# A change to a kernel

A Trainium2 kernel in Tile. Each change is traced through the code before it is run; then its result is given, and at the end why.

## The inputs

From the reference program:

~~~python
D_MODEL = 1024
BATCH = 1
SEQ = 512
DEPTH = 1
RET_HEADS = 8
RET_DK = 64
RET_DV = 128
DN_HEADS = 8
DN_DK = 128
DN_DV = 128
CHUNK = 128
SHORT_CONV = 4
FFN_CONV = 3
D_FF = 2816
ROPE_BASE = 10000.0
EPS = 1e-6
GN_EPS = 1e-5
RET_QK = RET_HEADS * RET_DK
RET_V = RET_HEADS * RET_DV
DN_QK = DN_HEADS * DN_DK
DN_V = DN_HEADS * DN_DV
SPLITS = (RET_QK, RET_QK, RET_V, RET_V, DN_QK, DN_QK, DN_V, DN_V, DN_HEADS, DN_HEADS, D_MODEL, D_MODEL)
D_IN = sum(SPLITS)
DN_CONV_CH = 2 * DN_QK + DN_V
kernel_name = "retention_gated_deltanet_convffn_hybrid"
_drawn_inputs = setup_inputs
def setup_inputs(seed: int = 0) -> dict:
    key = jax.random.key(seed)
    ks = jax.random.split(key, 20)
    f32 = jnp.float32
    nrm = lambda k, shape, s: jax.random.normal(k, shape, f32) * s
    dt = jnp.exp(jax.random.uniform(ks[6], (DEPTH, DN_HEADS), f32, np.log(1e-3), np.log(1e-1)))
    return {
        "x": jax.random.normal(ks[0], (BATCH, SEQ, D_MODEL), f32),
        "g_mix": 1.0 + nrm(ks[1], (DEPTH, D_MODEL), 0.05),
        "w_in": nrm(ks[2], (DEPTH, D_MODEL, D_IN), D_MODEL ** -0.5),
        "ret_norm_g": 1.0 + nrm(ks[3], (DEPTH, RET_V), 0.05),
        "dn_conv_w": nrm(ks[4], (DEPTH, SHORT_CONV, DN_CONV_CH), SHORT_CONV ** -0.5),
        "dn_a_log": jnp.log(jax.random.uniform(ks[5], (DEPTH, DN_HEADS), f32, 1.0, 16.0)),
        "dn_dt_bias": dt + jnp.log(-jnp.expm1(-dt)),
        "dn_norm_g": 1.0 + nrm(ks[7], (DEPTH, DN_DV), 0.05),
        "w_ret_br": nrm(ks[8], (DEPTH, RET_V, D_MODEL), RET_V ** -0.5),
        "w_dn_br": nrm(ks[9], (DEPTH, DN_V, D_MODEL), DN_V ** -0.5),
        "w_o": nrm(ks[10], (DEPTH, D_MODEL, D_MODEL), D_MODEL ** -0.5),
        "g_ffn": 1.0 + nrm(ks[11], (DEPTH, D_MODEL), 0.05),
        "w_up": nrm(ks[12], (DEPTH, D_MODEL, 2 * D_FF), D_MODEL ** -0.5),
        "ffn_conv_w": nrm(ks[13], (DEPTH, FFN_CONV, 2 * D_FF), FFN_CONV ** -0.5),
        "ffn_conv_b": nrm(ks[14], (DEPTH, 2 * D_FF), 0.01),
        "w_down": nrm(ks[15], (DEPTH, D_FF, D_MODEL), D_FF ** -0.5),
        "g_final": 1.0 + nrm(ks[16], (D_MODEL,), 0.05),
    }
def setup_inputs(seed=0):
    import zlib
    import numpy as np
    out = dict(_drawn_inputs(seed))
    spreads = {}
    factors = {'ret_norm_g': 3.634, 'dn_norm_g': 3.374, 'ffn_conv_b': 8.0}
    for name, (base, spread) in spreads.items():
        noise = np.random.default_rng([zlib.crc32(name.encode()), seed]).standard_normal(out[name].shape)
        drawn = base * np.exp(spread * noise) if base else spread * noise
        out[name] = __import__('jax').numpy.asarray(drawn.astype(out[name].dtype))
    for name, factor in factors.items():
        out[name] = (out[name] * factor).astype(out[name].dtype)
    return out
~~~

## The kernel

This version passes the check below. Parts that the changes do not touch are left out, as marked.

~~~python
import heapq
import math
from contextlib import ExitStack
import numpy as np
import concourse.bacc as bacc
import concourse.bass as bass
import concourse.tile as tile
from concourse import bass_utils, mybir
F32 = mybir.dt.float32
F32R = mybir.dt.float32r
AF = mybir.ActivationFunctionType
ALU = mybir.AluOpType
PSUM = bass.MemoryType.PSUM
DRAM = bass.MemoryType.DRAM
P = 128
T = 512
D = 1024
NT = T // P
KT = D // P
H = 8
RDK = 64
DFF = 2816
NF = DFF // P
EPS = 1e-6
GN_EPS = 1e-5
DK_SCALE = 128 ** -0.5
RQ, RK, RV, RG, DQ, DK_, DV_, DZ, DB, GR, GD = (
    0, 512, 1024, 2048, 3072, 4096, 5120, 6144, 7168, 7184, 8208)
# ... lines 29 to 38 stand in the diff
        for h in range(4 * g, 4 * g + 4):
            b += [("c", "w_in", o + h * P) for o in (DK_, DQ, DV_)]
        if g == 0:
            for o in (RQ, RK, RV, RV + 512):
# ... lines 43 to 60 stand in the diff
        self.clock = 0.0
        self.free = {}
        self.tasks = []
        self.n = 0
        self.now = None
        self.done = None
    def issue(self, engine, us):
        at = self.clock if self.now is None else self.now
        self.done = self.free[engine] = max(self.free.get(engine, 0.0), at) + us
    def product(self, us):
        self.clock += us
        self.done = self.clock
    def spawn(self, gen, after=0.0):
        self.n += 1
        heapq.heappush(self.tasks, ((self.clock if self.now is None else self.now) + after, self.n, gen))
    def poll(self):
        while self.tasks and self.tasks[0][0] <= self.clock:
            at, _, gen = heapq.heappop(self.tasks)
            self.now, self.done = at, None
            try:
                more = next(gen) or 0.0
                at = (at if self.done is None else self.done + self.HOP) + more
                self.n += 1
                heapq.heappush(self.tasks, (at, self.n, gen))
            except StopIteration:
                pass
            self.now = None
    def hold(self, cond):
        while not cond():
            self.clock = max(self.clock, self.tasks[0][0])
            self.poll()
# ... lines 92 to 94 left out
        self.order, self.name, self.engine, self.cost = order, name, engine, cost
# ... lines 96 to 109 left out
        self.order, self.engine = order, engine
    def matmul(self, out, lhsT, rhs, start, stop, **kw):
        m = max(lhsT.shape[-1], out.shape[-1])
        if lhsT.dtype == F32R:
            self.order.product(max(256, out.shape[-1]) / 2400)
        else:
            self.order.product(max(2 * m, 4 * out.shape[-1], 64) / 2400)
        self.engine.matmul(out, lhsT, rhs, start=start, stop=stop, **kw)
    def transpose(self, out, in_, identity):
        self.order.product(0.108)
        self.engine.transpose(out, in_, identity)
def body(nc, tc, ctx, io):
    sp = nc.sync
    order = Order()
    spawn, poll, hold = order.spawn, order.poll, order.hold
    vec = Engine(order, "vec", nc.vector, lambda n: 0.08 + 0.00104 * n)
# ... lines 126 to 129 left out
    heap = ctx.enter_context(tc.tile_pool(name="heap", bufs=1))
    wp = ctx.enter_context(tc.tile_pool(name="wp", bufs=1))
    mini = ctx.enter_context(tc.tile_pool(name="mini", bufs=1))
    psp = ctx.enter_context(tc.tile_pool(name="psp", bufs=8, space=PSUM))
    dram = ctx.enter_context(tc.tile_pool(name="dram", bufs=1, space=DRAM))
    mix = ExitStack()
    small = mix.enter_context(tc.tile_pool(name="small", bufs=1))
    late = []
    HEAP, HEAP2, RAWB, WB = 64, 17, 2, 4
    def S(name, dt=F32):
        return heap.tile([P, T], dt, name=name, tag="s", bufs=HEAP)
    def S2(name, dt=F32):
        return late[0].tile([P, T], dt, name=name, tag="s2", bufs=HEAP2)
    def s4(name, n=4, bufs=16):
        return mini.tile([P, n], F32, name=name, tag=f"n{n}", bufs=bufs)
    def PS(name):
        return psp.tile([P, T], F32, name=name, tag="ps")
    def v3(ap, n=4):
        return ap.rearrange("p (n f) -> p n f", n=n)
    def bc(ap, f=P):
        return ap.unsqueeze(2).to_broadcast([ap.shape[0], ap.shape[1], f])
    def ck(n, f=P):
# ... lines 152 to 182 stand in the diff
            return
# ... lines 184 to 190 stand in the diff
        yield
        lo = wp.tile([P, n], F32R, name="wlo", tag="wlo", bufs=WB)
# ... lines 193 to 198 stand in the diff
        count["take"] += 1
        assert BLOCKS[i][0] == kind
        hold(lambda: i in ready)
        hi, lo = ready.pop(i)
        n = 8 if kind == "c" else hi.shape[1] // 512
        return v3(hi, n), v3(lo, n)
    def used():
        spawn(weights(), 0.1)
    def mm3(ps, whi, wlo, xhi, xlo, start, stop):
        pe.matmul(ps, whi, xhi, start=start, stop=False)
        pe.matmul(ps, whi, xlo, start=False, stop=False)
        pe.matmul(ps, wlo, xhi, start=False, stop=stop)
    def dense_c(x, name):
        whi, wlo = take("c")
        ps = PS(name)
        for k in range(KT):
            mm3(ps, whi[:, k], wlo[:, k], x[0][k], x[1][k], k == 0, k == KT - 1)
            poll()
        used()
        return ps
    def dense_c_halves(x, names, ready_half, first=None):
        ws, pss = [], [PS(n) for n in names]
        for hf in range(2):
            c = ck(hf, 256)
            for i, ps in enumerate(pss):
                if hf == 0:
                    ws.append(take("c"))
                for k in range(KT):
                    hold(lambda: ready_half(hf, k))
                    if first and i == 0:
                        first(hf, k)
                    mm3(ps[:, c], ws[i][0][:, k], ws[i][1][:, k], x[0][k][:, c], x[1][k][:, c], k == 0, k == KT - 1)
                    poll()
                if hf:
                    used()
        return pss
    def dense_r(pss, x, k0=0, nb=4, last=KT, done=None, groups=(range(NT),), tail=1):
        blocks = {}
        parts = [ps if isinstance(ps, list) else [(slice(0, T), ps)] for ps in pss]
        def block(i, ts, part=None):
# ... lines 239 to 251 stand in the diff
                block(i, ts)
                if ts is groups[-1]:
                    used()
            for t in ts:
# ... lines 256 to 264 stand in the diff
    ident = cst[:, C_ID:C_ID + P]
    umask = cst[:, C_U:C_U + P]
    ones = const.tile([P, P], F32, name="ones")
    vec.memset(ones, 1.0)
    mhalf = const.tile([P, 4], F32, name="mhalf")
    vec.memset(mhalf, -0.5)
    def rsqrt(out, ms):
        pool.tensor_tensor(out, ms, mhalf[:, :out.shape[1]], ALU.pow)
    def load_rows(src, n, S=S):
        g = [S(f"{n}{i}") for i in range(2)]
        for i in range(2):
            sp.dma_start(g[i], src[ck(i, T)].partition_broadcast(P))
        return g
    def row_scale(ssq, out):
        r = s4("rs", 1)
        vec.scalar_tensor_tensor(r, ssq[:, :1], EPS, ssq[:, 1:], ALU.add, ALU.add)
        yield
        rsqrt(out, r)
    def half_ssq(ssq, i, half, junk):
        if i == 0:
            act.activation(junk, half, AF.Square, scale=1.0 / 32.0, accum_out=ssq[:, i:i + 1])
        else:
            vec.scalar_tensor_tensor(junk, half, 1.0 / 1024.0, half, ALU.mult, ALU.mult, accum_out=ssq[:, i:i + 1])
    def split(dst_hi, dst_lo, src, scale=None):
        if scale is None:
            act.copy(dst_hi, src)
            yield
            vec.tensor_tensor(dst_lo, src, dst_hi.bitcast(F32), ALU.subtract)
        else:
            act.activation(dst_hi, src, AF.Identity, scale=scale)
            yield
            vec.scalar_tensor_tensor(dst_lo, src, scale, dst_hi.bitcast(F32), ALU.mult, ALU.subtract)
    def transpose4(src, name):
        pt = PS(name)
        for n in range(NT):
            pe.transpose(pt[:, ck(n)], src[:, ck(n)], ident)
        return pt
    xv = io["x"].rearrange("(t p) d -> t p d", p=P)
    x_in = [[S(f"x{t}{i}") for i in range(2)] for t in range(NT)]
    alog = const.tile([P, H], F32, name="alog")
    dtb = const.tile([P, H], F32, name="dtb")
    for t in range(NT):
        for i in range(2):
            sp.dma_start(x_in[t][i], xv[t, :, ck(i, T)])
        if t == 0:
# ... lines 310 to 316 stand in the diff
    sp.dma_start(cst2, io["cst"][:, 256:])
    xs_all = [None] * NT
    warm = PS("warm")
    for _ in range(16):
        pe.matmul(warm[:, :P], ones, ones, start=True, stop=True)
    order.clock = 0.0
    def norm_in(t):
        xs = [S(f"xs{t}{i}") for i in range(2)]
        ssq = s4("ssqx", 2)
# ... lines 326 to 328 left out
        rr = s4("rr", 1)
        yield from row_scale(ssq, rr)
        yield
        vec.tensor_scalar(xs[0], x_in[t][0], rr, None, ALU.mult)
        if t < 2:
            act.activation(xs[1], x_in[t][1], AF.Identity, scale=rr)
        else:
            pool.tensor_scalar(xs[1], x_in[t][1], rr, None, ALU.mult)
        xs_all[t] = xs
    for t in range(NT):
        spawn(norm_in(t), (3.4, 4.9, 11.0, 12.6)[t])
    ba_hi = const.tile([P, 8 * 16], F32R, name="ba_hi")
    ba_lo = const.tile([P, 8 * 16], F32R, name="ba_lo")
    spawn(split(ba_hi, ba_lo, prm[:, P_BA:P_BA + P]), 5.5)
    ba_hi, ba_lo = v3(ba_hi, 8), v3(ba_lo, 8)
    for i in range(WB):
        spawn(weights(), (7.0, 13.0, 17.0, 21.0)[i])
    uhi = [S(f"uhi{k}", F32R) for k in range(KT)]
# ... lines 347 to 352 stand in the diff
    def u_half(hf):
        while not (xs_all[2 * hf] and xs_all[2 * hf + 1]):
            yield 0.1
        yield 0.5
        for k2 in range(KT // 2):
            pt = PS("pt")
            for kk in range(2):
                k = 2 * k2 + kk
                for t in range(2):
                    pe.transpose(pt[:, ck(2 * kk + t)], xs_all[2 * hf + t][k // 4][:, ck(k % 4)], ident)
            for kk in range(2):
                spawn(u_split(hf, 2 * k2 + kk, pt[:, ck(kk, 256)]), 0.1)
            yield -0.2
    for hf in range(2):
        spawn(u_half(hf), (4.0, 8.0)[hf])
# ... lines 368 to 448 left out
    def decay_tile(h):
# ... lines 450 to 454 left out
        act.activation(gb, gb, AF.Exp, scale=-1.0)
        yield
        em[h] = gb
    def conv_silu(ps, ci, name):
        w = prm[:, P_CW + 4 * ci:P_CW + 4 * ci + 4]
        acc = S(name)
        act.activation(acc, ps, AF.Identity, scale=w[:, 3:4])
        yield
        for j in (2, 1, 0):
            s = 3 - j
            vec.scalar_tensor_tensor(acc[:, s:], ps[:, :T - s], w[:, j:j + 1], acc[:, s:], ALU.mult, ALU.add)
# ... lines 466 to 470 left out
    NS = GH * NT
    NP = 4 * NS
    tts = [small.tile([P, NT, P], F32, name=f"tt{i}") for i in range(GH)]
    tas = [small.tile([P, NT, 64], F32, name=f"ta{i}") for i in range(2)]
    def clear():
        for tl in tts + tas:
# ... lines 477 to 482 stand in the diff
    heads = [dict(h=h, got=set()) for h in range(H)]
    def k_front(hd, ps):
        h = hd["h"]
        kT = hd["kT"] = yield from conv_silu(ps, 8 + h, f"k{h}")
        yield PW
        pkt = transpose4(kT, "pkt")
        pkk = PS("pkk")
# ... lines 490 to 492 left out
        A = hd["A"] = S(f"A{h}")
        ktok = hd["ktok"] = S(f"ktok{h}")
        ssk = s4("ssk")
        for n in range(NT):
            act.activation(A[:, ck(n)], pkt[:, ck(n)], AF.Square, accum_out=ssk[:, n:n + 1])
        while "G" not in have:
            yield 0.3
        for n in range(NT):
            act.activation(ktok[:, ck(n)], pkt[:, ck(n)], AF.Identity, scale=ekd[:, h, n:n + 1])
        yield -0.9
        vec.tensor_scalar(ssk, ssk, EPS, None, ALU.add)
        rk = s4("rk")
# ... lines 505 to 507 left out
        while h not in em:
# ... lines 509 to 593 left out
    def solve_up(hd, i):
        tt, ta, A = tts[i], tas[i % 2], v3(hd["A"])
# ... lines 596 to 636 left out
    doT = {}
    def scan(hd, i):
# ... lines 639 to 683 left out
        pt = transpose4(o, "pot")
        yield
        d = S(f"doT{h}")
        act.activation(d, pt, AF.Identity, scale=prm[:, P_DG:P_DG + 1])
        doT[h] = d
# ... lines 689 to 709 left out
    def rq_front(t, _, ps):
        x = rotary(ps, t, "qrot")
        yield PW
        pt = transpose4(x, "prqT")
# ... lines 714 to 717 left out
    def rk_front(t, _, ps):
        x = rotary(ps, t, f"krot{t}")
        yield PW
        pt = transpose4(x, "prkT")
# ... lines 722 to 725 left out
    def rv_front(c):
        def done(t, _, ps):
# ... lines 728 to 732 left out
    roT = {}
# ... lines 734 to 742 left out
        for sT, ps in zip(sTs, pss):
# ... lines 744 to 771 left out
        for e, po in enumerate(pos):
            spawn(ret_norm(2 * hp + e, po))
    def ret_norm(h, po):
# ... lines 775 to 780 left out
        rr, var = s4("rgn"), s4("rvar")
# ... lines 782 to 789 left out
        pt = transpose4(ro, "proT")
        yield
        d = S(f"roT{h}")
        act.activation(d, pt, AF.Identity, scale=prm[:, P_RG + h:P_RG + h + 1])
        roT[h] = d
    def ret_back():
        while any(a is None for a in (*rqT, *rkT, *(b for a in rv for b in a))):
            yield 0.3
        for hp in range(4):
            sTs = yield from ret_scores(hp)
            yield from ret_state(hp)
            spawn(ret_out(hp, sTs))
            yield 8.0
    pba = PS("pba")
    def ba_part(hf, k):
        c = ck(hf, 256)
        mm3(pba[:16, c], ba_hi[:, k], ba_lo[:, k], uhi[k][:, c], ulo[k][:, c], k == 0, k == KT - 1)
        if hf and k == KT - 1:
            spawn(decays(pba), 0.2)
    spawn(decay_tiles(range(GH)))
    def dn_front(g):
        for hd in heads[g * GH:(g + 1) * GH]:
            fronts = (k_front, q_front, v_front)
            names = ("pk", "pq", "pv")
            if hd["h"] == 0:
                pss = dense_c_halves(u, names[:2], lambda hf, k: (hf, k) in u_ready, ba_part)
                for f, ps in zip(fronts, pss):
                    spawn(f(hd, ps))
                fronts, names = fronts[2:], names[2:]
            for f, n in zip(fronts, names):
                spawn(f(hd, dense_c(u, n)))
        spawn(solve(g))
    dn_front(0)
# ... lines 823 to 873 stand in the diff
            sp.dma_start(h1[t][i], xv[t, :, ck(i, T)])
    u2hi = [S(f"u2hi{k}", F32R) for k in range(KT)]
    u2lo = [S(f"u2lo{k}", F32R) for k in range(KT)]
    ssqs = [s4("ssq1", 2) for _ in range(NT)]
    def o_done(i):
        def done(t, _, ps):
            vec.tensor_tensor(h1[t][i], ps, h1[t][i], ALU.add)
            yield
            junk = S("junk")
            half_ssq(ssqs[t], i, h1[t][i], junk)
            if i == 0:
                return
            yield
            rr = s4("rr", 1)
            yield from row_scale(ssqs[t], rr)
            yield
            for i2 in range(2):
                xs = S("hs")
                vec.tensor_scalar(xs, h1[t][i2], rr, None, ALU.mult)
                spawn(u2_out(t, i2, xs), 0.6 * (i2 + 1))
        return done
    u2_ready = set()
    def u2_out(t, k4, xs):
        pt = transpose4(xs, "pt")
        yield
        for kk in range(4):
            k = 4 * k4 + kk
            spawn(u2_split(t, k, pt[:, ck(kk)]))
    def u2_split(t, k, ps):
# ... lines 903 to 909 stand in the diff
        acc = S2("acc")
        act.activation(acc, ps, AF.Identity, scale=w[:, 2:3], bias=prm[:, P_FB + ci:P_FB + ci + 1])
        yield
        for j in (1, 0):
            s = 2 - j
# ... lines 915 to 943 stand in the diff
        gate[j] = a
        yield
    def ffn_b(j, ps):
        b = yield from ffn_conv(ps, NF + j)
        while j not in gate:
# ... lines 949 to 962 stand in the diff
    pss = dense_c_halves(u2, ("pa", "pb", "pa"), u2_half)
    spawn(ffn_a(0, pss[0]))
    spawn(ffn_b(0, pss[1]))
    spawn(ffn_a(1, pss[2]))
    spawn(ffn_b(1, dense_c(u2, "pb")))
    for j in range(2, NF):
        spawn(ffn_a(j, dense_c(u2, "pa")))
        spawn(ffn_b(j, dense_c(u2, "pb")))
    gfin = load_rows(io["g_final"], "gfin")
    ov = io["out"].rearrange("(t p) d -> t p d", p=P)
    ssqf = [s4("ssqf", 3) for _ in range(NT)]
    hg = {}
    sumf = [None] * NT
    at = [0]
    def operands():
        for p, (_, name) in enumerate(PRODUCTS):
            if name == "B11":
                continue
            while at[0] < p - 1:
                yield 0.5
            for k in range(NK):
                while (name, k) not in act_raw:
# ... lines 985 to 988 left out
    def into(t, i, ps, op, c=slice(0, T), last=False):
        hh, n = h1[t][i], i + (c.start > 0)
        vec.tensor_tensor(hh[:, c], hh[:, c], ps, op)
        yield
        if not last:
            return
        if (t, i) not in hg:
            hg[t, i] = S(f"hg{t}{i}")
        g = hg[t, i]
        junk = S("junk")
        act.activation(junk[:, c], hh[:, c], AF.Square, scale=1.0 / 32.0, accum_out=ssqf[t][:, n:n + 1])
        vec.tensor_tensor(g[:, c], hh[:, c], gfin[i][:, c], ALU.mult)
        yield
        sm = s4("sm", 1)
        if sumf[t] is None:
            vec.tensor_scalar(sm, ssqf[t][:, n:n + 1], EPS, None, ALU.add)
        else:
            vec.tensor_tensor(sm, sumf[t], ssqf[t][:, n:n + 1], ALU.add)
        sumf[t] = sm
        done[t] += c.stop - c.start
        if done[t] < D:
            return
        yield
        rr = s4("rr", 1)
        rsqrt(rr, sm)
        yield
        o = hg[t, 1 - i]
        act.activation(o, o, AF.Identity, scale=rr)
        vec.tensor_scalar(g, g, rr, None, ALU.mult)
# ... lines 1018 to 1079 stand in the diff
    idx = np.arange(P, dtype=f8)
    c = np.zeros((P, C_N), np.float32)
    c[:, C_ID:C_ID + P] = np.eye(P)
    c[:, C_U:C_U + P] = idx[:, None] <= idx[None, :]
    gamma = 1.0 - 2.0 ** (-5.0 - np.arange(H, dtype=f8))
    qd = gamma[:, None] ** (idx[None, :] + 1.0) * RDK ** -0.5
# ... lines 1086 to 1089 left out
    c[:, C_VD:C_VD + H] = gamma[None, :] ** -(idx[:, None] + 1.0)
    inv = (np.float32(10000.0) ** (-np.arange(0, RDK, 2, dtype=np.float32) / np.float32(RDK))).astype(np.float32)
    ang = (np.arange(T, dtype=np.float32)[:, None] * inv[None, :]).astype(f8)
    cos = np.concatenate([np.cos(ang)] * 2, 1).reshape(NT, P, RDK).transpose(1, 0, 2)
    sin = np.concatenate([-np.sin(ang), np.sin(ang)], 1).reshape(NT, P, RDK).transpose(1, 0, 2)
    c[:, C_RC:C_RC + 256] = cos.reshape(P, 256)
# ... lines 1096 to 1112 stand in the diff
    p[:, P_GF:P_GF + 8] = g_ffn.reshape(KT, P).T
    p[:, P_CW:P_CW + 96] = dn_conv_w.T.reshape(24, P, 4).transpose(1, 0, 2).reshape(P, 96)
    p[:, P_RG:P_RG + 8] = ret_norm_g.reshape(8, P).T
    p[:, P_DG] = dn_norm_g
    p[:, P_FW:P_FW + 132] = ffn_conv_w.T.reshape(44, P, 3).transpose(1, 0, 2).reshape(P, 132)
    p[:, P_FB:P_FB + 44] = ffn_conv_b.reshape(44, P).T
    p[:, P_BA:P_BA + P] = w_in[:, DB:DB + 16].reshape(KT, P, 16).transpose(1, 0, 2).reshape(P, P)
    return p
def kernel(**inputs):
    a = {k: np.asarray(v) for k, v in inputs.items()}
    ws = {k: a[k][0] for k in ("w_in", "w_dn_br", "w_ret_br", "w_o", "w_up", "w_down")}
# ... lines 1124 to 1130 stand in the diff
        "g_final": np.ascontiguousarray(a["g_final"]),
        "dn_a_log": np.ascontiguousarray(a["dn_a_log"][0]),
        "dn_dt_bias": np.ascontiguousarray(a["dn_dt_bias"][0]),
    }
    nc = bacc.Bacc("TRN2", target_bir_lowering=False, num_devices=1, dynamic_dma_scratch_size=1024)
    io = {k: nc.dram_tensor(k, v.shape, F32, kind="ExternalInput").ap() for k, v in arrays.items()}
    io["out"] = nc.dram_tensor("out", (T, D), F32, kind="ExternalOutput").ap()
    with tile.TileContext(nc) as tc:
        with ExitStack() as ctx:
            et = mybir.EngineType
            ctx.enter_context(tc.manual_schedule(engines={et.PE, et.Activation, et.DVE, et.Pool}))
            body(nc, tc, ctx, io)
    r = bass_utils.run_bass_kernel_spmd(nc, [arrays], core_ids=[0])
    return r.results[0]["out"].reshape(1, T, D)
~~~

## The check

Each version is built for the chip and then run in the instruction-level simulator with its race detector on. The run must end, and the outputs must be finite and agree with the reference within bounds. A version can fail by a data race, a semaphore race, a deadlock, NaN or inf, wrong values, a read of memory that it has not written, or a refusal by the build. The simulator fills memory that was never written with NaN and refuses most reads of bytes that still belong to an earlier tile. Tile gives a tile its slot at its first write; tiles of one tag take their slots in the order in which the code first writes them, while other ready work may be reordered; a deadlock over slots is found when the kernel is built.

## Change 1, to the kernel above

~~~diff
--- before.py
+++ after.py
@@ -29,10 +29,15 @@
 P_CW, P_RG, P_DG, P_FW, P_FB, P_BA, P_GM, P_GF, P_N = 0, 96, 104, 105, 237, 281, 409, 417, 425
 C_ID, C_U, C_QD, C_VD, C_GC, C_RC, C_RS, C_N = 0, 128, 256, 768, 776, 780, 1036, 1292
 NK = NF // 2
-KW = NK * 512
+HK = KT // 2
+DOWN = 4
+INNER = (HK, HK, HK, HK, NK)
 PRODUCTS = (("w11", "B11"), ("w12", "B21"), ("s2", "T2"), ("s1", "T1"), ("s3", "T3"), ("s4", "B22"), ("w22", "T4"))
 WD = {"w11": 0, "w12": 1, "w21": 2, "w22": 3}
-SUMS = (("s1", "w21", "w22"), ("s2", "w11", "s1"), ("s4", "w12", "s2"), ("s3", "w11", "w21"))
+SUMS = (("s1", "w21", "w22"), ("s3", "w11", "w21"), ("s2", "w11", "s1"), ("s4", "w12", "s2"))
+def quarter_blocks(s):
+    n = INNER[s]
+    return [("q", s, name, i, min(2, n - 2 * i)) for name, _ in PRODUCTS for i in range((n + 1) // 2)]
 def weight_blocks():
     b = []
     for g in range(2):
@@ -43,18 +48,16 @@
                 b += [("r", "w_in", 2 * i, o) for i in range(4)]
     b += [("c", "w_in", RG + c * P) for c in range(8)]
     b += [("c", "w_in", DZ + c * P) for c in range(8)]
-    for c in range(8):
-        b += [("c", "w_in", GD + c * P), ("c", "w_in", GR + c * P),
-              ("c", "w_dn_br", c * P), ("c", "w_ret_br", c * P)]
+    for s in range(DOWN):
+        b += quarter_blocks(s)
     for o in (0, 512):
         b += [("r", "w_o", 2 * i, o) for i in range(4)]
     for j in range(NF):
         b += [("c", "w_up", j * P), ("c", "w_up", DFF + j * P)]
-    for name, _ in PRODUCTS:
-        b += [("d", name, i, min(2, NK - 2 * i)) for i in range((NK + 1) // 2)]
+    b += quarter_blocks(DOWN)
     return b
 BLOCKS = weight_blocks()
-NB = sum(b[0] != "d" for b in BLOCKS)
+PLAIN = [b for b in BLOCKS if b[0] != "q"]
 class Order:
     HOP = 0.3
     def __init__(self):
@@ -152,31 +155,39 @@
         return slice(n * f, (n + 1) * f)
     PW = 0.6
     raws, ready = {}, {}
-    count = dict(fetch=0, split=0, take=0)
+    count = dict(fetch=0, split=0, take=0, plain=0)
+    free = {"wraw": RAWB, "wraw2": 0}
     def fetch():
-        i = count["fetch"]
-        if i < len(BLOCKS):
+        while count["fetch"] < len(BLOCKS) and any(free.values()):
+            tag = "wraw" if free["wraw"] else "wraw2"
+            free[tag] -= 1
+            i = count["fetch"]
+            count["fetch"] += 1
             b = BLOCKS[i]
-            if b[0] == "d":
-                n, own = 512 * b[3], (i - NB) % 4 < 2
-                raws[i] = (wp if own else late[0]).tile([P, n], F32, name="wraw" if own else "wraw2",
-                                                        tag="wraw" if own else "wraw2", bufs=RAWB)
-                sp.dma_start(raws[i], quarter(b[1])[:, 1024 * b[2]:1024 * b[2] + n])
+            n = 512 * b[4] if b[0] == "q" else D
+            raw = (wp if tag == "wraw" else late[0]).tile([P, n], F32, name=tag, tag=tag, bufs=RAWB)
+            if b[0] == "q":
+                sp.dma_start(raw, quarter(b[1], b[2])[:, 1024 * b[3]:1024 * b[3] + n])
             else:
-                raws[i] = wp.tile([P, D], F32, name="wraw", tag="wraw", bufs=RAWB)
-                sp.dma_start(raws[i], io["w"][i])
-            count["fetch"] += 1
-    sums = {n: dram.tile([P, KW], F32, name=n) for n, _, _ in SUMS}
-    def quarter(name):
-        return io["wd"][WD[name]] if name in WD else sums[name]
-    def presum():
-        for n, a, b in SUMS:
-            for i in range(4):
-                c = ck(i, KW // 4)
-                nc.gpsimd.dma_start(sums[n][:, c], quarter(a)[:, c])
-                yield 6.0
-                nc.gpsimd.dma_start(sums[n][:, c], quarter(b)[:, c], accum_op=ALU.add)
-                yield 8.0
+                sp.dma_start(raw, io["w"][count["plain"]])
+                count["plain"] += 1
+            raws[i] = raw, tag
+    sums = {(s, n): dram.tile([P, 512 * INNER[s] + 64], F32, name=f"{n}_{s}") for s in range(5) for n, _, _ in SUMS}
+    def quarter(s, name):
+        if name not in WD:
+            return sums[s, name]
+        return (io["wd"] if s == DOWN else io["wm"][s])[WD[name]]
+    def presum(s, parts, gap):
+        n = 512 * INNER[s] // parts
+        for add in range(2):
+            for name, a, b in SUMS:
+                for i in range(parts):
+                    c = ck(i, n)
+                    if add:
+                        nc.gpsimd.dma_start(sums[s, name][:, c], quarter(s, b)[:, c], accum_op=ALU.add)
+                    else:
+                        nc.gpsimd.dma_start(sums[s, name][:, c], quarter(s, a)[:, c])
+                    yield gap
     def weights():
         i = count["split"]
         if i == len(BLOCKS):
@@ -184,7 +195,7 @@
         count["split"] += 1
         while i not in raws:
             yield 0.3
-        raw = raws.pop(i)
+        raw, tag = raws.pop(i)
         n = raw.shape[1]
         hi = wp.tile([P, n], F32R, name="whi", tag="whi", bufs=WB)
         act.copy(hi, raw)
@@ -193,6 +204,7 @@
         vec.tensor_tensor(lo, raw, hi.bitcast(F32), ALU.subtract)
         ready[i] = (hi, lo)
         yield
+        free[tag] += 1
         fetch()
     def take(kind):
         i = count["take"]
@@ -239,13 +251,12 @@
             if i not in blocks:
                 blocks[i] = take("r")
             whi, wlo = blocks[i]
-            hold(lambda: x[1][k0 + 2 * i + 1] is not None)
+            hold(lambda: all(x(k0 + 2 * i + kk, t) for t in ts for kk in range(2)))
             for t in ts:
                 for kk in range(2):
                     k = k0 + 2 * i + kk
                     for c, ps in parts[t] if part is None else (part,):
-                        mm3(ps, x[0][k][:, ck(t)], x[1][k][:, ck(t)], whi[:, kk, c], wlo[:, kk, c],
-                            k == 0, k == last - 1)
+                        mm3(ps, *x(k, t), whi[:, kk, c], wlo[:, kk, c], k == 0, k == last - 1)
                         poll()
         for ts in groups:
             for i in range(nb - tail):
@@ -256,9 +267,49 @@
                 for n, part in enumerate(parts[t]):
                     for i in range(nb - tail, nb):
                         block(i, (t,), part)
-                        if t == NT - 1 and n == len(parts[t]) - 1:
+                        if ts is groups[-1] and t == ts[-1] and n == len(parts[t]) - 1:
                             used()
                     spawn(done(t, *part))
+    def product(p, opnd, nk, accs, tail=0):
+        name = PRODUCTS[p][1]
+        nb = (nk + 1) // 2
+        blocks = {}
+        def block(i, t, c, ps, first):
+            if i not in blocks:
+                blocks[i] = take("q")
+            whi, wlo = blocks[i]
+            for kk in range(whi.shape[1]):
+                k = 2 * i + kk
+                hold(lambda: (name, k) in opnd)
+                xhi, xlo = (a[:, ck(t)] for a in opnd[name, k])
+                s0, s1 = first and k == 0, k == nk - 1
+                pe.matmul(ps, xhi, whi[:, kk, c], start=s0, stop=False, skip_group_check=True)
+                pe.matmul(ps, xlo, whi[:, kk, c], start=False, stop=False, skip_group_check=True)
+                pe.matmul(ps, xhi, wlo[:, kk, c], start=False, stop=s1, skip_group_check=True)
+                poll()
+        for i in range(nb - tail):
+            for t in range(2):
+                for c, ps, first, _ in accs[t]:
+                    block(i, t, c, ps, first)
+            used()
+        for t in range(2):
+            for n, (c, ps, first, then) in enumerate(accs[t]):
+                for i in range(nb - tail, nb):
+                    block(i, t, c, ps, first)
+                    if t == 1 and n == len(accs[1]) - 1:
+                        used()
+                spawn(then, 0.1 if tail else 0.1 + 0.7 * t)
+    def halves(a):
+        return a[:, ck(0, 256)], a[:, ck(1, 256)]
+    def combine(raw, k, nk, y, z):
+        b11, b12 = halves(raw[k])
+        b21, b22 = halves(raw[k + nk])
+        (t3, t1), (t2, t4) = halves(y), halves(z)
+        vec.tensor_tensor(t3, b22, b12, ALU.subtract)
+        vec.scalar_tensor_tensor(t2, t3, -1.0, b11, ALU.mult, ALU.subtract)
+        vec.tensor_tensor(t1, b11, b12, ALU.subtract)
+        vec.scalar_tensor_tensor(t4, t2, -1.0, b21, ALU.mult, ALU.subtract)
+    full = slice(0, T)
     cst = const.tile([P, 256], F32, name="cst")
     cst2 = small.tile([P, C_N - 256], F32, name="cst2")
     prm = const.tile([P, P_N], F32, name="prm")
@@ -310,7 +361,9 @@
             sp.dma_start(cst, io["cst"][:, :256])
         if t == 1:
             sp.dma_start(prm, io["prm"])
+            free["wraw"] = 1
             fetch()
+    free["wraw"] = 1
     fetch()
     sp.dma_start(alog, io["dn_a_log"].partition_broadcast(P))
     sp.dma_start(dtb, io["dn_dt_bias"].partition_broadcast(P))
@@ -347,6 +400,8 @@
     ulo = [S(f"ulo{k}", F32R) for k in range(KT)]
     u = (uhi, ulo)
     u_ready = set()
+    def u_tile(k, t):
+        return uhi[k][:, ck(t)], ulo[k][:, ck(t)]
     def u_split(hf, k, pt):
         yield from split(uhi[k][:, ck(hf, 256)], ulo[k][:, ck(hf, 256)], pt, prm[:, P_GM + k:P_GM + k + 1])
         u_ready.add((hf, k))
@@ -477,6 +532,10 @@
             pool.memset(tl, 0.0)
             yield 3.0
     spawn(clear(), 30.0)
+    def presums():
+        for s in range(DOWN):
+            yield from presum(s, 1, 9.5)
+    spawn(presums(), 40.0)
     a_dram = [dram.tile([4, GH, NT, 32, 32], F32, name=f"a_dram{g}") for g in range(2)]
     x_dram = [dram.tile([4, GH, NT, 32, 32], F32, name=f"x_dram{g}") for g in range(2)]
     R32 = [ck(b, 32) for b in range(4)]
@@ -823,51 +882,147 @@
     for front in (rq_front, rk_front, rv_front(0), rv_front(1)):
         if front is rk_front:
             spawn(decay_tiles(range(GH, H)), 65.0)
-        dense_r([PS("pr") for _ in range(NT)], u, done=front)
+        dense_r([PS("pr") for _ in range(NT)], u_tile, done=front)
     spawn(ret_back())
     dn_front(1)
-    dd, rr_ = ([None] * 8, [None] * 8), ([None] * 8, [None] * 8)
-    def gate_out(ps, c, src, x, name):
-        sz = S("sz")
+    dd, rr_, uu = ({} for _ in range(3))
+    u_opnd, d_opnd, r_opnd = ({} for _ in range(3))
+    sums_of = {}
+    def combine_c(raw, x, c):
+        y, z = S(f"{x}y{c}"), S(f"{x}z{c}")
+        combine(raw, c, HK, y, z)
+        sums_of[x, c] = y, z
+    def gate_out(ps, c, src, raw, x):
+        sz = S(f"{x}{c}")
         act.activation(sz, ps, AF.Silu)
         while c not in src:
             yield 0.3
         yield
         vec.tensor_tensor(sz, sz, src.pop(c), ALU.mult)
-        hi, lo = S(f"{name}h{c}", F32R), S(f"{name}l{c}", F32R)
-        yield
-        yield from split(hi, lo, sz)
-        x[0][c], x[1][c] = hi, lo
-    for src, x, name in ((roT, rr_, "rr"), (doT, dd, "dd")):
+        raw[c] = sz
+        yield
+    def u_raw():
+        for k in (0, 4, 1, 5, 2, 6, 3, 7):
+            uu[k] = S(f"ur{k}")
+            pool.tensor_tensor(uu[k], uhi[k].bitcast(F32), ulo[k].bitcast(F32), ALU.add)
+            yield 3.0
+            if k >= HK:
+                combine_c(uu, "u", k - HK)
+                yield 1.0
+    for k in range(HK):
+        for i, (j, t) in (("B11", (0, 0)), ("B21", (1, 0)), ("B22", (1, 1))):
+            u_opnd[i, k] = tuple(a[k + HK * j][:, ck(t, 256)] for a in u)
+    def parts_of(opnd, names, src):
+        hi, lo = S("oh", F32R), S("ol", F32R)
+        yield from split(hi, lo, src)
+        for (name, k), h, l in zip(names, halves(hi), halves(lo)):
+            opnd[name, k] = h, l
+    def part_of(opnd, name, k, src):
+        hi, lo = halves(S("o", F32R))
+        yield from split(hi, lo, src)
+        opnd[name, k] = hi, lo
+    now = [-1]
+    def operands_c(opnd, raw, x, gap, since):
+        if raw:
+            for c in range(HK):
+                while now[0] < since[0]:
+                    yield 0.5
+                spawn(part_of(opnd, "B11", c, raw[c][:, ck(0, 256)]))
+                yield gap
+            for c in range(HK):
+                while now[0] < since[1]:
+                    yield 0.5
+                spawn(parts_of(opnd, (("B21", c), ("B22", c)), raw[c + HK]))
+                combine_c(raw, x, c)
+                yield gap
+        for c in range(HK):
+            while (x, c) not in sums_of or now[0] < since[2]:
+                yield 0.5
+            spawn(parts_of(opnd, (("T2", c), ("T4", c)), sums_of[x, c][1]))
+            yield gap
+        for c in range(HK):
+            while now[0] < since[3]:
+                yield 0.5
+            spawn(parts_of(opnd, (("T3", c), ("T1", c)), sums_of[x, c][0]))
+            yield gap
+    for src, raw, x in ((roT, rr_, "r"), (doT, dd, "d")):
+        if x == "d":
+            spawn(u_raw(), 8.0)
         for c in range(8):
-            spawn(gate_out(dense_c(u, "pz"), c, src, x, name))
+            spawn(gate_out(dense_c(u, "pz"), c, src, raw, x))
     hold(lambda: not order.tasks)
     mix.close()
     late.append(ctx.enter_context(tc.tile_pool(name="heap2", bufs=1, reuse_waits="tile")))
-    m = ([None] * 8, [None] * 8)
-    def merge(c, sgs, pys):
-        for sg, py in zip(sgs, pys):
-            vec.tensor_tensor(sg, sg, py, ALU.mult)
-        vec.tensor_tensor(sgs[0], sgs[0], sgs[1], ALU.add)
-        hi, lo = S2(f"mh{c}", F32R), S2(f"ml{c}", F32R)
-        yield
-        yield from split(hi, lo, sgs[0])
-        m[0][c], m[1][c] = hi, lo
-    def sigmoid(sg, ps):
-        act.activation(sg, ps, AF.Sigmoid)
-        yield
-    for c in range(8):
-        sgs, pys = [], []
-        for _ in range(2):
-            ps = dense_c(u, "pgate")
-            sg = S2("sg")
-            spawn(sigmoid(sg, ps))
-            sgs.append(sg)
-        for x in (dd, rr_):
-            pys.append(dense_c(x, "py"))
-        spawn(merge(c, sgs, pys))
-    hold(lambda: not order.tasks)
-    spawn(presum())
+    free["wraw2"] = RAWB
+    fetch()
+    def all_operands():
+        yield from operands_c(u_opnd, None, "u", 1.2, (0, 0, 0, 0))
+        yield from operands_c(d_opnd, dd, "d", 2.0, (8, 9, 12, 13))
+        yield from operands_c(r_opnd, rr_, "r", 2.0, (16, 18, 20, 21))
+    spawn(all_operands())
+    mh, ml = {}, {}
+    gates = [{}, {}]
+    merged = {}
+    def m_tile(k, t):
+        i = k // HK
+        if (t, i) not in ml:
+            return None
+        return mh[t, i][:, ck(k % HK)], ml[t, i][:, ck(k % HK)]
+    def m_out(t, i, r):
+        yield 0.2
+        pt = transpose4(r, "pmt")
+        yield
+        hi, lo = S(f"mh{t}{i}", F32R), S(f"ml{t}{i}", F32R)
+        yield from split(hi, lo, pt)
+        mh[t, i], ml[t, i] = hi, lo
+    def gate_end(s, t, i, r, ps):
+        if ps is None:
+            act.activation(r, r, AF.Sigmoid)
+        else:
+            act.activation(r, ps, AF.Sigmoid, scale=-1.0)
+        gates[s][t, i] = r
+        yield
+    def branch_end(s, t, i, r, ps):
+        g = gates[s - 2].pop((t, i))
+        if ps is None:
+            vec.tensor_tensor(r, r, g, ALU.mult)
+        else:
+            vec.scalar_tensor_tensor(r, ps, -1.0, g, ALU.mult, ALU.mult)
+        if s == 2:
+            merged[t, i] = r
+            return
+        vec.tensor_tensor(r, r, merged.pop((t, i)), ALU.add)
+        yield
+        yield from m_out(t, i, r)
+    def matrix(s, opnd):
+        res = {}
+        end = branch_end if s >= 2 else gate_end
+        def copied(t, i, ps, sign=1.0):
+            r = res[t, i] = (S if s % 3 else S2)(f"res{s}")
+            act.activation(r, ps, AF.Identity, scale=sign)
+            yield
+        def ended(t, i, ps, op):
+            r = res.pop((t, i))
+            vec.tensor_tensor(r, r, ps, op)
+            yield
+            yield from end(s, t, i, r, None)
+        def only(t, i, ps):
+            yield from end(s, t, i, (S if s % 3 else S2)(f"res{s}"), ps)
+        def prod(p, accs, tail=0):
+            now[0] = len(PRODUCTS) * s + p
+            product(p, opnd, HK, accs, tail)
+        A, C = ([PS("py") for _ in range(2)] for _ in range(2))
+        prod(0, [[(full, A[t], True, copied(t, 0, A[t]))] for t in range(2)])
+        prod(1, [[(full, C[t], True, ended(t, 0, C[t], ALU.add))] for t in range(2)])
+        prod(2, [[(full, A[t], False, copied(2 + t, 0, A[t]))] for t in range(2)])
+        E = [PS("py") for _ in range(2)]
+        prod(3, [[(full, E[t], True, copied(2 + t, 1, E[t], -1.0))] for t in range(2)])
+        prod(4, [[(full, A[t], False, ended(2 + t, 1, A[t], ALU.subtract))] for t in range(2)])
+        prod(5, [[(full, E[t], False, ended(2 + t, 0, E[t], ALU.add))] for t in range(2)])
+        prod(6, [[(full, A[t], False, only(t, 1, A[t]))] for t in range(2)], tail=1)
+    for s, opnd in enumerate((u_opnd, u_opnd, d_opnd, r_opnd)):
+        matrix(s, opnd)
+    spawn(presum(DOWN, 4, 7.0))
     h1 = [[S(f"h1_{t}{i}") for i in range(2)] for t in range(NT)]
     for t in range(NT):
         for i in range(2):
@@ -903,7 +1058,7 @@
         yield from split(u2hi[k][:, ck(t)], u2lo[k][:, ck(t)], ps, prm[:, P_GF + k:P_GF + k + 1])
         u2_ready.add((t, k))
     for i in range(2):
-        dense_r([PS("po") for _ in range(NT)], m, done=o_done(i), groups=((0, 1), (2, 3)) if i else (range(NT),))
+        dense_r([PS("po") for _ in range(NT)], m_tile, done=o_done(i), groups=((0, 1), (2, 3)) if i else ((2, 3), (0, 1)))
     u2 = (u2hi, u2lo)
     def ffn_conv(ps, ci):
         w = prm[:, P_FW + 3 * ci:P_FW + 3 * ci + 3]
@@ -915,29 +1070,20 @@
             vec.scalar_tensor_tensor(acc[:, s:], ps[:, :T - s], w[:, j:j + 1], acc[:, s:], ALU.mult, ALU.add)
         yield
         return acc
-    act_raw, parts = {}, {}
+    f_raw, act_raw, parts = {}, {}, {}
     gate = {}
-    def pair(name, S=S):
-        t = S(name)
-        return t[:, ck(0, 256)], t[:, ck(1, 256)]
     def operand(name, k, src):
         x = S(f"{name}{k}", F32R)
         hi, lo = x[:, ck(0, 256)], x[:, ck(1, 256)]
         yield from split(hi, lo, src)
         parts[name, k] = hi, lo
-    def combine(k):
-        b11, b12 = act_raw["B11", k], act_raw["B12", k]
-        b21, b22 = act_raw["B21", k], act_raw["B22", k]
-        t3, t1 = pair(f"y{k}")
-        t2, t4 = pair(f"z{k}", S2 if k < 9 else S)
-        vec.tensor_tensor(t3, b22, b12, ALU.subtract)
-        vec.scalar_tensor_tensor(t2, t3, -1.0, b11, ALU.mult, ALU.subtract)
-        vec.tensor_tensor(t1, b11, b12, ALU.subtract)
-        vec.scalar_tensor_tensor(t4, t2, -1.0, b21, ALU.mult, ALU.subtract)
-        for n, t in (("T1", t1), ("T2", t2), ("T3", t3), ("T4", t4)):
-            act_raw[n, k] = t
-        for n in ("B11", "B12"):
-            del act_raw[n, k]
+    def combine_f(k):
+        y, z = S(f"y{k}"), (S2 if k < 9 else S)(f"z{k}")
+        combine(f_raw, k, NK, y, z)
+        act_raw["T3", k], act_raw["T1", k] = halves(y)
+        act_raw["T2", k], act_raw["T4", k] = halves(z)
+        act_raw["B21", k], act_raw["B22", k] = halves(f_raw.pop(k + NK))
+        del f_raw[k]
     def ffn_a(j, ps):
         a = yield from ffn_conv(ps, j)
         act.activation(a, a, AF.Silu)
@@ -949,14 +1095,12 @@
             yield 0.3
         r = S(f"r{j}")
         vec.tensor_tensor(r, gate.pop(j), b, ALU.mult)
-        i, k = divmod(j, NK)
-        for t in range(2):
-            act_raw[f"B{i + 1}{t + 1}", k] = r[:, ck(t, 256)]
-        yield
-        if i == 0:
-            yield from operand("B11", k, act_raw["B11", k])
+        f_raw[j] = r
+        yield
+        if j < NK:
+            yield from operand("B11", j, r[:, ck(0, 256)])
         else:
-            combine(k)
+            combine_f(j - NK)
             yield
     def u2_half(hf, k):
         return (2 * hf, k) in u2_ready and (2 * hf + 1, k) in u2_ready
@@ -1018,62 +1162,25 @@
         for k in (1 - i, i):
             sp.dma_start(ov[t, :, ck(k, T)], hg[t, k])
     done = [0] * NT
-    def down(p, accs, start, tail=None):
-        name = PRODUCTS[p][1]
+    def down(p, accs, tail=0):
         at[0] = p
-        nb = (NK + 1) // 2
-        blocks = {}
-        def block(i, t, c, ps, first):
-            if i not in blocks:
-                blocks[i] = take("d")
-            whi, wlo = blocks[i]
-            for kk in range(whi.shape[1]):
-                k = 2 * i + kk
-                hold(lambda: (name, k) in parts)
-                xhi, xlo = (a[:, ck(t)] for a in parts[name, k])
-                s0, s1 = first and k == 0, k == NK - 1
-                pe.matmul(ps, xhi, whi[:, kk, c], start=s0, stop=False, skip_group_check=True)
-                pe.matmul(ps, xlo, whi[:, kk, c], start=False, stop=False, skip_group_check=True)
-                pe.matmul(ps, xhi, wlo[:, kk, c], start=False, stop=s1, skip_group_check=True)
-                poll()
-        lead = nb - (tail or 0)
-        for i in range(lead):
-            for t in range(2):
-                for c, ps, first, _ in accs[t]:
-                    block(i, t, c, ps, first)
-            used()
-        if tail:
-            for t in range(2):
-                for n, (c, ps, first, then) in enumerate(accs[t]):
-                    for i in range(lead, nb):
-                        block(i, t, c, ps, first)
-                        if t == 1 and n == len(accs[1]) - 1:
-                            used()
-                    spawn(then)
-        else:
-            for t in range(2):
-                for _, _, _, then in accs[t]:
-                    if then is not None:
-                        spawn(then, 0.1 + 0.7 * t)
-    full = slice(0, T)
-    for _ in range(2):
-        fetch()
+        product(p, parts, NK, accs, tail)
     A, C, E = ([PS("pd") for _ in range(2)] for _ in range(3))
-    down(0, [[(full, A[t], True, into(t, 0, A[t], ALU.add))] for t in range(2)], True)
-    down(1, [[(full, C[t], True, into(t, 0, C[t], ALU.add, last=True))] for t in range(2)], True)
-    down(2, [[(full, A[t], False, into(2 + t, 0, A[t], ALU.add))] for t in range(2)], False)
-    down(3, [[(full, E[t], True, into(2 + t, 1, E[t], ALU.subtract))] for t in range(2)], True)
+    down(0, [[(full, A[t], True, into(t, 0, A[t], ALU.add))] for t in range(2)])
+    down(1, [[(full, C[t], True, into(t, 0, C[t], ALU.add, last=True))] for t in range(2)])
+    down(2, [[(full, A[t], False, into(2 + t, 0, A[t], ALU.add))] for t in range(2)])
+    down(3, [[(full, E[t], True, into(2 + t, 1, E[t], ALU.subtract))] for t in range(2)])
     def fifth(t):
         yield from into(2 + t, 1, A[t], ALU.subtract, last=True)
         if t == 1:
             yield from into(1, 1, A[1], ALU.subtract)
-    down(4, [[(full, A[t], False, fifth(t))] for t in range(2)], False)
-    down(5, [[(full, E[t], False, into(2 + t, 0, E[t], ALU.add, last=True))] for t in range(2)], False)
+    down(4, [[(full, A[t], False, fifth(t))] for t in range(2)])
+    down(5, [[(full, E[t], False, into(2 + t, 0, E[t], ALU.add, last=True))] for t in range(2)])
     F = [PS("pd") for _ in range(2)]
-    halves = [ck(n, 256) for n in range(2)]
+    cs = [ck(n, 256) for n in range(2)]
     down(6, [[(full, A[0], False, into(0, 1, A[0], ALU.subtract, last=True))],
-             [(c, f[:, :256], True, into(1, 1, f[:, :256], ALU.subtract, c, last=True)) for c, f in zip(halves, F)]],
-         False, tail=4)
+             [(c, f[:, :256], True, into(1, 1, f[:, :256], ALU.subtract, c, last=True)) for c, f in zip(cs, F)]],
+         tail=4)
     hold(lambda: not order.tasks)
 def constants():
     f8 = np.float64
@@ -1096,17 +1203,18 @@
     c[:, C_RS:C_RS + 256] = sin.reshape(P, 256)
     return c
 def pack_weights(ws):
-    w = np.empty((NB, P, D), np.float32)
-    for i, b in enumerate(BLOCKS[:NB]):
+    w = np.empty((len(PLAIN), P, D), np.float32)
+    for i, b in enumerate(PLAIN):
         if b[0] == "c":
             m = ws[b[1]][:, b[2]:b[2] + P].reshape(KT, P, P)
         else:
             m = ws[b[1]][b[2] * P:(b[2] + 2) * P, b[3]:b[3] + 512].reshape(2, P, 512)
         w[i] = m.transpose(1, 0, 2).reshape(P, D)
     return w
-def pack_down(w):
-    q = w.reshape(2, NK, P, 2, 512).transpose(3, 0, 2, 1, 4)
-    return np.ascontiguousarray(q.reshape(4, P, KW))
+def pack_quarters(w):
+    n = w.shape[0] // P // 2
+    q = w.reshape(2, n, P, 2, 512).transpose(3, 0, 2, 1, 4)
+    return np.ascontiguousarray(q.reshape(4, P, n * 512))
 def pack_params(g_mix, g_ffn, dn_conv_w, ret_norm_g, dn_norm_g, ffn_conv_w, ffn_conv_b, w_in):
     p = np.empty((P, P_N), np.float32)
     p[:, P_GM:P_GM + 8] = g_mix.reshape(KT, P).T
@@ -1124,7 +1232,9 @@
     arrays = {
         "x": np.ascontiguousarray(a["x"][0]),
         "w": pack_weights(ws),
-        "wd": pack_down(ws["w_down"]),
+        "wm": np.stack([pack_quarters(m) for m in (ws["w_in"][:, GD:GD + D], ws["w_in"][:, GR:GR + D],
+                                                   ws["w_dn_br"], ws["w_ret_br"])]),
+        "wd": pack_quarters(ws["w_down"]),
         "prm": pack_params(a["g_mix"][0], a["g_ffn"][0], a["dn_conv_w"][0], a["ret_norm_g"][0], a["dn_norm_g"][0],
                            a["ffn_conv_w"][0], a["ffn_conv_b"][0], ws["w_in"]),
         "cst": constants(),
~~~

### Trace

1. Hunks in order.
 - Tables: `INNER`, `DOWN`, reordered `SUMS`, and "q" blocks replace the GD/GR/branch "c" blocks and the "d" blocks.
 - `fetch`: a `free` count per tag `wraw`/`wraw2`.
 - `sums`: twenty DRAM tiles, rows padded by 64. `presum(s, parts, gap)` does copies first, then adds.
 - `dense_r`: takes a function `x(k, t)` and has a new `used()` condition.
 - `product`, `combine`, `halves` become shared. Startup sets `free["wraw"]` to 1 twice. `presums` is spawned at 40.
 - Gates and branches become four seven-product matrices over six PSUM tiles each, with `S`/`S2` results; `mh`/`ml` are made by PE transposes.
 - FFN and down are renamed onto the shared code. The host packs `wm`.

2. Is the order of sums right? The copy pass writes s1←w21, s3←w11, s2←w11, s4←w12. The add pass does s1+=w22, s3+=w21, s2+=s1, s4+=s2. s1 is complete before s2 reads it and s2 before s4 reads it. Each `accum_op` follows its copy in program order on a DRAM tile that Tile tracks, the same mechanism as before. For s<4 a row is 2048 elements, equal to the CCE maximum of 2048 that the Trainium skill's DMA page gives. For DOWN, 5632/4 = 1408.

3. Is a sum fetched before it is written in program order? Matrix presums take 8 DMAs × 9.5 = 76 each from 40, so s=0 ends near 116. A dense_c costs 24 × 512/2400 = 5.1. Twelve (61), four dense_r (82), twelve more (61) and sixteen (82) put the end of DZ near 286. Fetching runs about six blocks ahead (4 split, 2 raw), reaching s2_0 near the end of DZ. s=3 ends near 344, but `hold(lambda: not order.tasks)` before `mix.close()` drains the generator first. For DOWN, 32 × 7 = 224 compares with w_o 41 plus 44 × 5.1 = 225, and the first s2_4 block is the thirteenth of that stage. Writes come first.

4. Fetch slots: `free["wraw"] = 1; fetch()` runs twice and loads blocks 0 and 1, two slots for RAWB=2. The loop decrements before allocating, and `free[tag] += 1` comes after both the ACT copy and the DVE subtract are issued. `wraw2` opens at 2 only after `late.append`. `count["plain"]` indexes `w` in `PLAIN` order, the order the host packs. The last NK block has n = 512, so `take` gives one slice and `whi.shape[1]` is 1.

5. Does the algebra hold? Index 2·colhalf+rowhalf makes w12 the lower rows of the left columns. T3=B22−B12, T2=−T3−B11, T1=B11−B12, T4=−T2−B21.
 - (t,0): P1+P2 is the left output.
 - (2+t,0): P1+P3+P4+P6 = w11·B12 + w12·B22.
 - (2+t,1): −P4−(P1+P3+P5) leaves w21·B12 + w22·B22.
 - (t,1): −(P1+P3+P5+P7) leaves w21·B11 + w22·B21.
 `copied(..., -1.0)`, `ended(..., ALU.subtract)` and the −1 in `only`'s two endings give those signs.

6. Could A be overwritten before it is read? `copied(t, 0, A[t])` is spawned at 0.1 and 0.8 after product 0. Product 1 lasts 24 × 0.213 = 5.1, so its polls trace the ACT read before product 2 writes A; Tile then orders read and write. The same gap separates the E copy (traced in product 4) from product 5, and the A read (product 5) from product 6. `res.pop` finds its key each time. Products 2, 4 and 6 start with `first=False`, so `has_written` stays set and they add, as the PSUM page of the Trainium skill states for a matmul without first_mm. Each tile has its own bank.

7. PSUM slots: A, C and E are 6 of 8; the next A takes the spare two, and C's banks are free by then. In matrix 3 `pmt` tiles need a bank each while C is released after product 1's read. Nothing waits on an unissued read that itself needs the blocked PE write.

8. Do heap slots run out of 64? Matrix 1, products 9 to 11: uhi/ulo[4..7] 8, u T tiles 16, results 6, r raw 8, d B 12, d y/z 8 = 58. At 12 and 13: T pairs come while u tiles leave, about 60. Matrix 2 at 18: d 24, results 6, gates 8, r B 12, y/z 8 and raw leaving = 58. Matrix 3: at most 28 r, 16 merged and gates, 16 mh/ml = 60, falling. `S2` holds 8 of 17. Before the drain, `u_raw` adds about 10, while r keeps 8 instead of 16; the scan tiles are in left-out lines. No overflow is shown.

9. Are operands ready, under the right names? B11 is u[k] first half; B21 and B22 are u[k+4] halves. y gives (T3,T1), z gives (T2,T4), matching `combine`. d B11 opens at `now` 8 and is needed at 14; r B11 opens at 16, needed at 21; r T2 at 20, needed at 23. While `hold` waits, `all_operands` keeps a task on the heap. Pool reads only SBUF in `u_raw`. `branch_end` has one PSUM input.

10. w_o: `m_tile(k, t)` gives `mh[t, k//4][:, ck(k%4)]`, the transpose of the result's columns 4i+n, so channel k. It returns None until both are written, and `hold` tests all t and kk. With two groups, 4 blocks are kept for WB=4, and `used()` in the last group runs once per block: 3 lead, 1 tail at `t == ts[-1]`. Group (0,1) being last now works with that condition. o_done(0) writes ssq column 0 for every t before column 1 finishes.

11. Gate pairing: s=0 is GD with s=2 dn, s=1 is GR with s=3 ret, through `gates[s - 2]`; wm is stacked in that order, and GD+1024 = 9232 = D_IN. In down, `parts` holds the names `product` asks for. `full`, `cs` and `halves` do not collide.

12. Weighing: no fault found. The riskiest new access is accumulating into A while the partial is copied out, closed by the spawn delay against 5.1 of product time plus Tile's ordering. Residual risk is heap slots near 60 of 64 and in the left-out scan lines. The forecast is a pass.

Verdict before the run: it passes the check (chance of passing: 84 in 100).

### Result

The version passed the check. It also gave the right result on a Trainium2 chip.

## Why change 1 passed

A near version deadlocked:

~~~text
DeadlockException: Deadlock detected!
Tile ol_5131 (needed by I-5141, InstTensorTensor from kernel.py::109) is waiting for a slot of tag 's' of pool 'heap' (bufs=64); all of that tag's slots are held by dy0_4904, dy1_4951, dy2_4996, dy3_5056, dz1_4952, dz2_4997, dz3_5057, o_4793, o_4820, o_4851, o_4879, oh_4699, oh_4706, oh_4716, oh_4728, oh_4739, oh_4758, oh_4769, oh_4783, oh_4910, oh_4957, oh_5002, oh_5062, oh_5103, oh_5130, ol_4700, ol_4707, ol_4717, ol_4729, ol_4740, ol_4759, ol_4770, ol_4784, ol_4911, ol_4958, ol_5003, ol_5063, ol_5104, r0_3621, r1_3665, r2_3709, r3_3752, r4_3795, r5_3837, r6_3882, r7_3943, res0_4748, res0_47 [cut]
[cut]
~~~

From that version to this one:

~~~diff
--- before.py
+++ after.py
@@ -173,5 +173,5 @@
                 count["plain"] += 1
             raws[i] = raw, tag
-    sums = {(s, n): dram.tile([P, 512 * INNER[s]], F32, name=f"{n}_{s}") for s in range(5) for n, _, _ in SUMS}
+    sums = {(s, n): dram.tile([P, 512 * INNER[s] + 64], F32, name=f"{n}_{s}") for s in range(5) for n, _, _ in SUMS}
     def quarter(s, name):
         if name not in WD:
@@ -922,22 +922,26 @@
         yield from split(hi, lo, src)
         opnd[name, k] = hi, lo
-    def operands_c(opnd, raw, x, gap):
-        for c in range(HK) if raw else ():
-            while c not in raw:
-                yield 0.3
-            spawn(part_of(opnd, "B11", c, raw[c][:, ck(0, 256)]))
-            yield gap
-        for c in range(HK) if raw else ():
-            while c + HK not in raw:
-                yield 0.3
-            spawn(parts_of(opnd, (("B21", c), ("B22", c)), raw[c + HK]))
-            combine_c(raw, x, c)
-            yield gap
+    now = [-1]
+    def operands_c(opnd, raw, x, gap, since):
+        if raw:
+            for c in range(HK):
+                while now[0] < since[0]:
+                    yield 0.5
+                spawn(part_of(opnd, "B11", c, raw[c][:, ck(0, 256)]))
+                yield gap
+            for c in range(HK):
+                while now[0] < since[1]:
+                    yield 0.5
+                spawn(parts_of(opnd, (("B21", c), ("B22", c)), raw[c + HK]))
+                combine_c(raw, x, c)
+                yield gap
         for c in range(HK):
-            while (x, c) not in sums_of:
-                yield 0.3
+            while (x, c) not in sums_of or now[0] < since[2]:
+                yield 0.5
             spawn(parts_of(opnd, (("T2", c), ("T4", c)), sums_of[x, c][1]))
             yield gap
         for c in range(HK):
+            while now[0] < since[3]:
+                yield 0.5
             spawn(parts_of(opnd, (("T3", c), ("T1", c)), sums_of[x, c][0]))
             yield gap
@@ -953,7 +957,7 @@
     fetch()
     def all_operands():
-        yield from operands_c(u_opnd, None, "u", 1.2)
-        yield from operands_c(d_opnd, dd, "d", 3.0)
-        yield from operands_c(r_opnd, rr_, "r", 3.0)
+        yield from operands_c(u_opnd, None, "u", 1.2, (0, 0, 0, 0))
+        yield from operands_c(d_opnd, dd, "d", 2.0, (8, 9, 12, 13))
+        yield from operands_c(r_opnd, rr_, "r", 2.0, (16, 18, 20, 21))
     spawn(all_operands())
     mh, ml = {}, {}
@@ -969,5 +973,5 @@
         pt = transpose4(r, "pmt")
         yield
-        hi, lo = S2(f"mh{t}{i}", F32R), S2(f"ml{t}{i}", F32R)
+        hi, lo = S(f"mh{t}{i}", F32R), S(f"ml{t}{i}", F32R)
         yield from split(hi, lo, pt)
         mh[t, i], ml[t, i] = hi, lo
@@ -995,5 +999,5 @@
         end = branch_end if s >= 2 else gate_end
         def copied(t, i, ps, sign=1.0):
-            r = res[t, i] = (S if s < 2 else S2)(f"res{s}")
+            r = res[t, i] = (S if s % 3 else S2)(f"res{s}")
             act.activation(r, ps, AF.Identity, scale=sign)
             yield
@@ -1004,14 +1008,17 @@
             yield from end(s, t, i, r, None)
         def only(t, i, ps):
-            yield from end(s, t, i, (S if s < 2 else S2)(f"res{s}"), ps)
+            yield from end(s, t, i, (S if s % 3 else S2)(f"res{s}"), ps)
+        def prod(p, accs, tail=0):
+            now[0] = len(PRODUCTS) * s + p
+            product(p, opnd, HK, accs, tail)
         A, C = ([PS("py") for _ in range(2)] for _ in range(2))
-        product(0, opnd, HK, [[(full, A[t], True, copied(t, 0, A[t]))] for t in range(2)])
-        product(1, opnd, HK, [[(full, C[t], True, ended(t, 0, C[t], ALU.add))] for t in range(2)])
-        product(2, opnd, HK, [[(full, A[t], False, copied(2 + t, 0, A[t]))] for t in range(2)])
+        prod(0, [[(full, A[t], True, copied(t, 0, A[t]))] for t in range(2)])
+        prod(1, [[(full, C[t], True, ended(t, 0, C[t], ALU.add))] for t in range(2)])
+        prod(2, [[(full, A[t], False, copied(2 + t, 0, A[t]))] for t in range(2)])
         E = [PS("py") for _ in range(2)]
-        product(3, opnd, HK, [[(full, E[t], True, copied(2 + t, 1, E[t], -1.0))] for t in range(2)])
-        product(4, opnd, HK, [[(full, A[t], False, ended(2 + t, 1, A[t], ALU.subtract))] for t in range(2)])
-        product(5, opnd, HK, [[(full, E[t], False, ended(2 + t, 0, E[t], ALU.add))] for t in range(2)])
-        product(6, opnd, HK, [[(full, A[t], False, only(t, 1, A[t]))] for t in range(2)], tail=1)
+        prod(3, [[(full, E[t], True, copied(2 + t, 1, E[t], -1.0))] for t in range(2)])
+        prod(4, [[(full, A[t], False, ended(2 + t, 1, A[t], ALU.subtract))] for t in range(2)])
+        prod(5, [[(full, E[t], False, ended(2 + t, 0, E[t], ALU.add))] for t in range(2)])
+        prod(6, [[(full, A[t], False, only(t, 1, A[t]))] for t in range(2)], tail=1)
     for s, opnd in enumerate((u_opnd, u_opnd, d_opnd, r_opnd)):
         matrix(s, opnd)
~~~

The likeliest place to break was the 64 slots of tag `s` in pool `heap`, because three sets of operands for the matrices are now made there ahead of use. What paces them is `while now[0] < since[0]:` and its three siblings, with `now[0] = len(PRODUCTS) * s + p` set before each product and the thresholds (8, 9, 12, 13) and (16, 18, 20, 21).

The near version had no such gate. `operands_c` waited only until its sources existed, with a gap of 3.0, so d and r operands were made as fast as the clock let them. Its message says all slots of `s` were full when an `ol` tile needed one. The holders listed include `dy0` to `dy3`, three `dz`, many `oh`/`ol` pairs, four `o`, `r0` to `r7` and `res0` tiles: operands made early beside raw tiles not yet consumed. The list is cut, so the full count is not printed.

The same edit moved `res` of stage 0 to `S2`, `res` of stage 2 to `S`, and `mh`/`ml` to `S`. Which of these moves was needed besides the gate is not run apart. The rule, from the message: a tile whose tag has every slot held, with the releases behind the waiting work, is a deadlock at build.

The trace in hindsight. Step 8 decided it: it took the 64 slots as the risk and counted them by product index. Its totals near 58 and 60 are hand estimates for the matrices; only its count before the drain rests on left-out scan lines.

Step 12 is off in rank: "The riskiest new access is accumulating into A while the partial is copied out"; the near run shows slot pressure in `s` was the closer risk.

Step 6 says "the E copy (traced in product 4) from product 5", which the 0.1 and 0.8 delays support.

Step 3's times are estimates that ignore holds. The pass settles the slot doubt for the build and, with the chip result, the sums' order.

To carry over. When a change makes operands ahead of use from one shared tag, count the live tiles of that tag at each stage and find the line that holds the producer back until earlier tiles are released.
